# A change to a kernel

A Trainium2 kernel in Tile for eight cores. Each change is traced through the code before it is run; then its result is given, and at the end why.

## The inputs

From the reference program:

~~~python
D_MODEL = 1024
BATCH = 1
SEQ = 512
DEPTH = 1
N_META = 16
CHUNK = 128
PAD = CHUNK - N_META
RET_HEADS = 4
RET_DK = D_MODEL // RET_HEADS
RET_DV = 2 * RET_DK
SB_HEADS = D_MODEL // 64
SB_DH = 64
D_FF = -(-8 * D_MODEL // (3 * 256)) * 256
ROPE_BASE = 10000.0
NORM_EPS = 1e-6
GN_EPS = 1e-5
PROJ_SPLIT = (
    RET_HEADS * RET_DK,
    RET_HEADS * RET_DK,
    RET_HEADS * RET_DV,
    RET_HEADS * RET_DV,
    SB_HEADS * SB_DH,
    SB_HEADS * SB_DH,
    SB_HEADS * SB_DH,
    D_MODEL,
    D_MODEL,
)
PROJ_WIDTH = sum(PROJ_SPLIT)
kernel_name = "hybrid_retention_stickbreaking_block"
_drawn_inputs = setup_float32
def setup_float32(seed: int = 0) -> dict:
    key = jax.random.key(0)
    ks = jax.random.split(key, 12)
    f32 = jnp.float32
    nrm = lambda k, shape, fan: jax.random.normal(k, shape, f32) * (fan ** -0.5)
    gain = lambda k: 1.0 + 0.02 * jax.random.normal(k, (DEPTH, D_MODEL), f32)
    return {
        "x": jax.random.normal(ks[0], (BATCH, SEQ, D_MODEL), f32),
        "meta_tokens": jax.random.normal(ks[1], (N_META, D_MODEL), f32),
        "w_in": nrm(ks[2], (DEPTH, D_MODEL, PROJ_WIDTH), D_MODEL),
        "w_ret_out": nrm(ks[3], (DEPTH, RET_HEADS * RET_DV, D_MODEL), RET_HEADS * RET_DV),
        "w_sb_out": nrm(ks[4], (DEPTH, SB_HEADS * SB_DH, D_MODEL), SB_HEADS * SB_DH),
        "w_out": nrm(ks[5], (DEPTH, D_MODEL, D_MODEL), D_MODEL),
        "w_ffn_in": nrm(ks[6], (DEPTH, D_MODEL, 2 * D_FF), D_MODEL),
        "w_ffn_out": nrm(ks[7], (DEPTH, D_FF, D_MODEL), D_FF),
        "norm_mix_pre": gain(ks[8]),
        "norm_mix_post": gain(ks[9]),
        "norm_ffn_pre": gain(ks[10]),
        "norm_ffn_post": gain(ks[11]),
    }
def setup_float32(seed=0):
    import zlib
    import numpy as np
    out = dict(_drawn_inputs(seed))
    spreads = {}
    factors = {'norm_mix_post': 3.466, 'norm_ffn_pre': 3.518, 'norm_ffn_post': 4.904}
    for name, (base, spread) in spreads.items():
        noise = np.random.default_rng([zlib.crc32(name.encode()), seed]).standard_normal(out[name].shape)
        drawn = base * np.exp(spread * noise) if base else spread * noise
        out[name] = __import__('jax').numpy.asarray(drawn.astype(out[name].dtype))
    for name, factor in factors.items():
        out[name] = (out[name] * factor).astype(out[name].dtype)
    return out
def setup_inputs():
    return {k: jnp.asarray(v).astype(jnp.bfloat16) for k, v in setup_float32(0).items()}
~~~

## The kernel

This version passes the check below. Parts that the changes do not touch are left out, as marked.

~~~python
import numpy as np
import ml_dtypes
from concourse import mybir, bass
AF = mybir.ActivationFunctionType
ALU = mybir.AluOpType
BF = mybir.dt.bfloat16
F32 = mybir.dt.float32
ALL = [list(range(8))]
NEG = -1.0e30
def input_shard_spec():
    return {}
def _tables():
    bf = ml_dtypes.bfloat16
    half = 128
    inv = 10000.0 ** (-np.arange(half, dtype=np.float64) / half)
    pos = np.concatenate([np.arange(512) + 16, np.arange(16)]).astype(np.float64)
    ang = inv[:, None] * pos[None, :]
    rot = np.concatenate([np.cos(ang), np.sin(ang)], axis=1)
    decay = np.zeros((4, 128, 1024))
    s = np.arange(128)[:, None].astype(np.float64)
    t = np.arange(512)[None, :].astype(np.float64)
    for h in range(4):
        lg = np.log1p(-(2.0 ** (-5.0 - h)))
        decay[h, :, :512] = np.where(t >= s, np.exp(lg * np.maximum(t - s, 0)), 0.0) / 16.0
        decay[h, :16, 512:] = np.exp(lg * (16 + t - s[:16])) / 16.0
    i = np.arange(128)
    ident = np.eye(128)
# ... lines 28 to 38 stand in the diff
    rot_np, decay_np, mats_np = _tables()
    rot_d = nc.inline_tensor(rot_np, name="rot_tab")
    decay_d = nc.inline_tensor(decay_np, name="decay_tab")
    mats_d = nc.inline_tensor(mats_np, name="mats_tab")
    pid = nc.sync.partition_id()
    head = pid // 2
    x, meta = ins["x"], ins["meta_tokens"]
# ... lines 46 to 58 stand in the diff
            return ps.tile(list(shape), dt, name="bank", tag="bank")
# ... lines 60 to 69 stand in the diff
        nc.gpsimd.memset(xm[:], 0.0)
        nc.scalar.dma_start(out=xm[0:16, :], in_=meta[:, :])
        nc.scalar.dma_start(out=xm[32:48, :], in_=meta[:, :])
        ident, tri, nones, mask = (mats[:, i, :] for i in range(4))
        trim = mats[:64, 4, 0:64]
        nonem = (mats[:, 4, 64:128], mats[:, 5, 0:64])
        gpre = T([128, 8], BF, "gpre")
        nc.scalar.dma_start(out=gpre[:], in_=ins["norm_mix_pre"][0, :].rearrange("(k p) -> p k", p=128))
        def wload(name, col0, n, mult):
            t = T([128, 8, n], BF, name)
            load(out=t[:], in_=w_in[0, :, bass.ds(mult * n + col0, n)].rearrange("(k p) c -> p k c", p=128))
            return t
        w_sq = wload("w_sq", 6144, 128, pid)
        w_sk = wload("w_sk", 7168, 128, pid)
        w_sv = wload("w_sv", 8192, 128, pid)
        w_rk = wload("w_rk", 1024, 256, head)
        w_rq = wload("w_rq", 0, 256, head)
        rot = T([128, 2, 528], BF, "rot")
        load(out=rot[:], in_=rot_d[:, :].rearrange("p (a t) -> p a t", a=2))
        w_rv = wload("w_rv", 2048, 256, pid)
        dec = T([128, 2, 512], BF, "dec")
        load(out=dec[:], in_=decay_d[bass.ds(head, 1), :, :].rearrange("o p (a t) -> p (o a) t", a=2))
# ... lines 92 to 104 stand in the diff
        load(out=w_so[:], in_=ins["w_sb_out"][0].rearrange("(k p) c -> p k c", p=128))
        w_ro = T([128, 16, 1024], BF, "w_ro")
        for a in range(2):
            load(out=w_ro[:, 8 * a:8 * a + 8, :], in_=ins["w_ret_out"][0, 1024 * a:1024 * a + 1024, :].rearrange("(k p) c -> p k c", p=128))
        w_o = T([128, 8, 1024], BF, "w_o")
        load(out=w_o[:], in_=ins["w_out"][0, :, :].rearrange("(k p) c -> p k c", p=128))
        nhalf = T([128, 8], F32, "nhalf")
        nc.gpsimd.memset(nhalf[:], -0.5)
        hnT = T([128, 8, 560], BF, "hnT")
        junk = T([128, 1024], BF, "junk")
        junk2 = T([128, 1024], BF, "junk2")
        gpf = T([128, 8], F32, "gpf")
        nc.vector.tensor_copy(gpf[:], gpre[:])
        tiny = T([128, 1], F32, "tiny")
        nc.gpsimd.memset(tiny[:], 0.0)
# ... lines 120 to 123 left out
        pairm = T([128, 128], F32, "pairm")
        pts = [P((128, 2, 512), BF) for _ in range(4)]
        ptm = P((128, 8, 48), BF)
        def square(eng, src, p, c):
            if eng == "a":
                nc.scalar.activation(junk[:p], src, AF.Square, accum_out=ssq[:p, c:c + 1])
            else:
                nc.vector.scalar_tensor_tensor(junk2[:p], src, 1.0, src, op0=ALU.mult, op1=ALU.mult, accum_out=ssq[:p, c:c + 1])
        for c in range(4):
            for k in range(8):
                nc.tensor.transpose(pts[k // 2][:, k % 2, 128 * c:128 * c + 128], xs[:, c, 128 * k:128 * k + 128], ident)
        for k in range(8):
            nc.tensor.transpose(ptm[:, k, :], xm[:, 128 * k:128 * k + 128], ident[:48, :48])
        square("a", xs[:, 0, :], 128, 0)
        square("d", xs[:, 1, :], 128, 1)
        square("a", xs[:, 2, :], 128, 2)
        for k in range(8):
            if k % 2 == 0:
                nc.scalar.activation(hnT[:, k, 0:512], pts[k // 2][:, k % 2, :], AF.Copy, scale=gpf[:, k:k + 1])
            else:
                nc.vector.tensor_scalar(hnT[:, k, 0:512], pts[k // 2][:, k % 2, :], gpf[:, k:k + 1], None, op0=ALU.mult)
        square("d", xs[:, 3, :], 128, 3)
        square("a", xm[:], 48, 4)
# ... lines 147 to 152 stand in the diff
        nc.vector.tensor_scalar(ms5[:], ssq[:], 1.0 / 1024, 1e-6, op0=ALU.mult, op1=ALU.add)
        nc.gpsimd.tensor_tensor(rs5[:], ms5[:], nhalf[:, 0:5], op=ALU.pow)
        def projT(w, lo, with_meta=False):
            b = P()
            for k in range(8):
                nc.tensor.matmul(b[:], lhsT=w[:, k, lo:lo + 128], rhs=hnT[:, k, 0:512], start=k == 0, stop=k == 7)
            m = None
            if with_meta:
                m = P((128, 16))
                for k in range(8):
                    nc.tensor.matmul(m[:], lhsT=w[:, k, lo:lo + 128], rhs=hnT[:, k, 512:528], start=k == 0, stop=k == 7)
            return b, m
        def vproj(w, n, mm):
            per = 512 // n
            out = []
            for g in range(4 // per):
                b = P((128, per, n))
                for i in range(per):
                    c = g * per + i
                    for k in range(8):
                        nc.tensor.matmul(b[:, i, :], lhsT=hnT[:, k, 128 * c:128 * c + 128], rhs=w[:, k, :], start=k == 0, stop=k == 7)
                out.append(b)
            m = P((mm, n))
            for k in range(8):
                nc.tensor.matmul(m[:], lhsT=hnT[:, k, 512:512 + mm], rhs=w[:, k, :], start=k == 0, stop=k == 7)
            return out, m
        def pairproj(wa, wb):
            out = []
            for g in range(2):
                b = P((128, 4, 128))
                for i in range(4):
                    t0 = 64 * (4 * g + i)
                    for k in range(8):
                        for a, w in ((0, wa), (1, wb)):
                            nc.tensor.matmul(b[64 * a:64 * a + 64, i, :], lhsT=hnT[:, k, t0:t0 + 64], rhs=w(k), start=k == 0, stop=k == 7)
# ... lines 188 to 202 stand in the diff
        br = P()
        bk, m = projT(w_sk, 0, True)
        for c in range(4):
            nc.tensor.matmul(br[:, 128 * c:128 * c + 128], lhsT=rs5[:, c:c + 1].to_broadcast([128, 128]), rhs=identf[:], start=True, stop=True)
        brm = P((128, 16))
        nc.tensor.matmul(brm[:], lhsT=rs5[:16, 4:5].to_broadcast([16, 128]), rhs=identf[:16, :16], start=True, stop=True)
        nc.scalar.activation(rsb[:], br[:], AF.Copy)
        rsbm = T([128, 16], F32, "rsbm")
        nc.scalar.activation(rsbm[:], brm[:], AF.Copy)
        nc.vector.tensor_tensor(rsq[:], rs5[:], rs5[:], op=ALU.mult)
        sqT = T([128, 512], BF, "sqT")
        nc.vector.scalar_tensor_tensor(sqT[:], bq[:], 0.125, rsb[:], op0=ALU.mult, op1=ALU.mult)
        skT = T([128, 512], BF, "skT")
        nc.vector.tensor_tensor(skT[:], bk[:], rsb[:], op=ALU.mult)
        skm = T([128, 64], BF, "skm")
# ... lines 218 to 227 left out
        def q0(j):
            return max(j - 1, 0) * 128
        def nrow(j):
            return 16 if j == 0 else 128
# ... lines 232 to 234 left out
        spaT = T([128, 14, 512], BF, "spaT")
        sp, aT = spaT[:, 0:7, :], spaT[:, 7:14, :]
        def view(t, h, j, lo, hi):
            i, c = where[h, j]
            return t[:, i, c + lo - q0(j):c + hi - q0(j)]
        def zmm(group, tiles, final):
            todo = [(t, e) for t, i in zip(tiles, group) for e in banks[i]]
            todo.sort(key=lambda te: te[1][2])
            for t, (h, j, lo) in todo:
                n = 512 - q0(j)
                k0 = 128 * (j - 1)
                nc.tensor.matmul(t[:, lo:lo + n], lhsT=skT[64 * h:64 * h + 64, k0:k0 + 128], rhs=sqT[64 * h:64 * h + 64, q0(j):512], start=lo == 0, stop=False)
            for t, (h, j, lo) in todo:
                nc.tensor.matmul(t[:, lo:lo + 128], lhsT=ident, rhs=mask, start=False, stop=final and (lo > 0 or j != 2))
        def soft(group):
            tiles = [P() for _ in group]
            zmm(group, tiles, True)
            for t, i in zip(tiles, group):
                nc.scalar.activation(sp[:, i, 0:wide[i]], t[:, 0:wide[i]], AF.Softplus)
        def zmeta(stop):
# ... lines 255 to 263 stand in the diff
        r3 = T([128, 2, 512], BF, "r3")
        r2 = T([128, 2, 512], BF, "r2")
        r1 = T([128, 2, 512], BF, "r1")
        for h in range(2):
            for dst, j, src in ((r3, 3, None), (r2, 2, r3), (r1, 1, r2)):
                a0, a1 = q0(j), q0(j) + 128
                nc.vector.tensor_copy(dst[:, h, a0:a1], view(sp, h, j, a0, a1))
                other = view(sp, h, 4, 384, 512) if src is None else src[:, h, a1:512]
                nc.vector.tensor_tensor(dst[:, h, a1:512], view(sp, h, j, a1, 512), other, op=ALU.add)
        def attn(group):
            tiles = [P() for _ in group]
            zmm(group, tiles, False)
            for t, i in zip(tiles, group):
                for h, j, lo in banks[i]:
                    n = 512 - q0(j)
                    nc.tensor.matmul(t[:, lo:lo + n], lhsT=tri, rhs=sp[:, i, lo:lo + n], start=False, stop=j == 4)
                    if j < 4:
                        src, t0 = {1: (r2, 128), 2: (r3, 256), 3: (None, 384)}[j]
                        rhs = view(sp, h, 4, 384, 512) if src is None else src[:, h, t0:512]
                        nc.tensor.matmul(t[:, lo + t0 - q0(j):lo + n], lhsT=nones, rhs=rhs, start=False, stop=j != 2)
                nc.scalar.activation(aT[:, i, 0:wide[i]], t[:, 0:wide[i]], AF.Exp)
        def attn_meta():
            t = zmeta(False)
            nc.tensor.matmul(t[:64, :], lhsT=trim, rhs=sp[:64, 6, :], start=False, stop=False)
            for h in range(2):
                nc.tensor.matmul(t[:64, :], lhsT=nonem[h], rhs=r1[:, h, :], start=False, stop=h == 1)
            nc.scalar.activation(aT[:64, 6, :], t[:64, :], AF.Exp)
        kraw = T([128, 2, 528], BF, "kraw")
        qraw = T([128, 2, 512], BF, "qraw")
        def rkp(i):
            b, m = projT(w_rk, 128 * i, True)
            nc.scalar.activation(kraw[:, i, 0:512], b[:], AF.Copy)
            nc.vector.tensor_copy(kraw[:, i, 512:528], m[:])
        def rqp(i):
            b, _ = projT(w_rq, 128 * i)
            nc.scalar.activation(qraw[:, i, :], b[:], AF.Copy)
# ... lines 300 to 339 stand in the diff
        for j in (1, 2, 3, 4):
            for h in range(2):
                nc.tensor.matmul(yb[64 * h:64 * h + 64, q0(j):512], lhsT=sv[:, j, 64 * h:64 * h + 64],
# ... lines 343 to 369 stand in the diff
            bank = P((128, 2, 128))
            for ii in range(2):
# ... lines 372 to 523 stand in the diff
~~~

## The check

Each version is built for the chip and then run in the instruction-level simulator with its race detector on. The run must end, and the outputs must be finite and agree with the reference within bounds. A version can fail by a data race, a semaphore race, a deadlock, NaN or inf, wrong values, a read of memory that it has not written, or a refusal by the build. The simulator fills memory that was never written with NaN and refuses most reads of bytes that still belong to an earlier tile. Tile gives a tile its slot at its first write; tiles of one tag take their slots in the order in which the code first writes them, while other ready work may be reordered; a deadlock over slots is found when the kernel is built.

## Change 1, to the kernel above

~~~diff
--- before.py
+++ after.py
@@ -28,11 +28,12 @@
     tri = -(i[:, None] >= i[None, :]).astype(np.float64)
     ones = -np.ones((128, 128))
     mask = np.where(i[:, None] >= i[None, :], NEG, 0.0)
+    quad = (i[:, None] % 32 == i[None, :] % 32).astype(np.float64)
     pair = (i[:, None] % 64 == i[None, :] % 64).astype(np.float64)
     seg = lambda n: np.concatenate([np.full((n, 16), v) for v in (1, 0, 2, 0)], axis=1)
     trim = np.zeros((128, 64))
     trim[0:16, 0:16] = trim[32:48, 32:48] = tri[:16, :16]
-    mats = np.concatenate([ident, tri, ones, mask, trim, -1.0 * (seg(128) == 1), -1.0 * (seg(128) == 2), np.zeros((128, 64)), pair], axis=1)
+    mats = np.concatenate([ident, tri, ones, mask, trim, -1.0 * (seg(128) == 1), -1.0 * (seg(128) == 2), np.zeros((128, 64)), pair, quad], axis=1)
     return rot.astype(bf), decay.astype(bf), mats.astype(bf)
 def kernel(tc, ins, outs):
     nc = tc.nc
@@ -46,13 +47,13 @@
     w_in = ins["w_in"]
     import contextlib
     with contextlib.ExitStack() as es:
-        es.enter_context(tc.manual_schedule(engines={mybir.EngineType.PE, mybir.EngineType.Activation, mybir.EngineType.DVE, mybir.EngineType.Pool}))
+        es.enter_context(tc.manual_schedule(engines={mybir.EngineType.PE, mybir.EngineType.Activation, mybir.EngineType.DVE, mybir.EngineType.Pool, mybir.EngineType.SP}))
         pool = es.enter_context(tc.sbuf_pool(name="sb", bufs=1))
         ps = es.enter_context(tc.psum_pool(name="ps", bufs=8))
-        tags = {"rn": "w_sq", "th": "w_sq", "u": "w_sk", "sgx": "w_sk", "sgo": "w_sv", "gown": "xm", "qraw": "rsb", "hn2": "ysT", "res": "ysT", "h2T": "skT", "ysnd": "rot", "traw": "dec", "tg": "dec", "aall": "w_rv", "w_fo1": "w_ro", "ms_": "sqT", "mg": "skT", "uT": "graw", "xs": "t0", "h2all": "t0", "w_fo2": "w_so", "hnT": "t3", "rall": "t3",
-                "w_rk": "t4", "w_fa": "t4", "w_rq": "t5", "w_fb": "t5", "r1": "t6", "tha": "t6", "r2": "t7", "sa": "t7",
-                "r3": "t8", "act": "t8", "tmpp1": "junk2", "tmpp3": "junk2", "krc": "tb", "qrc": "tb",
-                "krs": "tc", "qrs": "tc", "kraw": "td", "h1": "td", "zz": "zz"}
+        tags = {"th": "w_sq", "u": "w_sk", "sgx": "w_sk", "sgo": "w_sv", "yc": "w_sq", "kraw": "td", "uT": "graw", "sbr": "ysT",
+                "xs": "t0", "h2allA": "t0", "h2allB": "t4", "w_rk": "t4", "w_rq": "t5", "aallA": "w_rv", "aallB": "w_rg", "w_fo1": "w_ro", "w_fo2": "w_so", "scr2": "hnT", "scr": "t5", "w_f": "spaT", "rallA": "t6", "rallB": "t7",
+                "r1": "t6", "r2": "t7", "actA": "r3", "krc": "tb", "qrc": "tb", "krs": "tc", "qrs": "tc", "ysnd": "rot",
+                "gt": "junk2", "msT": "sqT"}
         def T(shape, dt, name):
             return pool.tile(shape, dt, name=name, tag=tags.get(name, name))
         def P(shape=(128, 512), dt=F32):
@@ -60,10 +61,10 @@
         load = nc.sync.dma_start
         def after(ld, other):
             tc.add_manual_dep(ld.ins, other.ins.name, mybir.DependencyInfo(mybir.DependencyClass.Sync, mybir.DependencyReason.DATA), reason="load after exchange")
-        mats = T([128, 7, 128], BF, "mats")
+        mats = T([128, 8, 128], BF, "mats")
         xs = T([128, 4, 1024], BF, "xs")
         load(out=xs[:, 0, :], in_=x[0, 0:128, :])
-        nc.scalar.dma_start(out=mats[:], in_=mats_d[:, :].rearrange("p (a b) -> p a b", a=7))
+        nc.scalar.dma_start(out=mats[:], in_=mats_d[:, :].rearrange("p (a b) -> p a b", a=8))
         for c in range(1, 4):
             load(out=xs[:, c, :], in_=x[0, 128 * c:128 * (c + 1), :])
         xm = T([48, 1024], BF, "xm")
@@ -92,13 +93,16 @@
         w_rg = wload("w_rg", 4096, 256, pid)
         w_ga = wload("w_ga", 9216, 128, pid)
         w_gb = wload("w_gb", 10240, 128, pid)
-        xo = T([128, 512], BF, "xo")
-        gmp = T([128, 512], BF, "gmp")
-        gfp = T([128, 512], BF, "gfp")
+        xp = T([128, 512], BF, "xp")
         for h in range(2):
-            load(out=xo[64 * h:64 * h + 64, :], in_=x[0, bass.ds(pid * 64, 64), 512 * h:512 * h + 512])
-            load(out=gmp[64 * h:64 * h + 64, :], in_=ins["norm_mix_post"][0:1, 512 * h:512 * h + 512].to_broadcast([64, 512]))
-            load(out=gfp[64 * h:64 * h + 64, :], in_=ins["norm_ffn_post"][0:1, 512 * h:512 * h + 512].to_broadcast([64, 512]))
+            load(out=xp[64 * h:64 * h + 64, :], in_=x[0, bass.ds(pid * 64, 64), 512 * h:512 * h + 512])
+        xo = T([128, 2, 256], BF, "xo")
+        gmp = T([128, 256], BF, "gmp")
+        gfp = T([128, 256], BF, "gfp")
+        for q in range(4):
+            load(out=xo[32 * q:32 * q + 32, :, :], in_=x[0, bass.ds(pid * 64, 64), 256 * q:256 * q + 256].rearrange("(a t) c -> t a c", a=2))
+            load(out=gmp[32 * q:32 * q + 32, :], in_=ins["norm_mix_post"][0:1, 256 * q:256 * q + 256].to_broadcast([32, 256]))
+            load(out=gfp[32 * q:32 * q + 32, :], in_=ins["norm_ffn_post"][0:1, 256 * q:256 * q + 256].to_broadcast([32, 256]))
         gffn = T([128, 8], BF, "gffn")
         load(out=gffn[:], in_=ins["norm_ffn_pre"][0, :].rearrange("(k p) -> p k", p=128))
         w_so = T([128, 8, 1024], BF, "w_so")
@@ -147,6 +151,8 @@
         nc.vector.tensor_tensor(hnT[:, :, 512:560], ptm[:], gpre[:].unsqueeze(2).to_broadcast([128, 8, 48]), op=ALU.mult)
         nc.gpsimd.tensor_copy(identf[:], ident)
         nc.gpsimd.tensor_copy(pairm[:], mats[:, 6, :])
+        quadm = T([128, 128], F32, "quadm")
+        nc.gpsimd.tensor_copy(quadm[:], mats[:, 7, :])
         ms5 = T([128, 5], F32, "ms5")
         rs5 = T([128, 5], F32, "rs5")
         rsq = T([128, 5], F32, "rsq")
@@ -188,15 +194,15 @@
                 out.append(b)
             return out
         def exchange(cc, n, dst, src, **pattern):
-            i = cc.remote_dma_broadcast_einops(dst[:], src, remote_sem=cc.sems[n], **pattern)
-            cc.wait_inc(cc.sems[n], i, acquire=[dst[:]])
+            i = cc.remote_dma_broadcast_einops(dst, src, remote_sem=cc.sems[n], **pattern)
+            cc.wait_inc(cc.sems[n], i, acquire=[dst])
             return cc.last_trigger
         A2A = dict(rearrange="R p S f -> S p R f")
         ysall = T([128, 8, 64], BF, "ysall")
         gall = T([128, 8, 128], BF, "gall")
         yall = T([128, 8, 66], F32, "yall")
-        tall = T([128, 8, 128], BF, "tall")
-        cm1 = tc.collective(replica_groups=ALL, shared_outs=[ysall[:], gall[:], yall[:], tall[:]], sems=4)
+        tall = T([128, 8, 2, 64], BF, "tall")
+        cm1 = tc.collective(replica_groups=ALL, shared_outs=[ysall[:], gall[:], yall[:], tall[:].rearrange("p r g f -> p r (g f)")], sems=4)
         cc1 = cm1.__enter__()
         bq, _ = projT(w_sq, 0)
         rsb = T([128, 512], F32, "rsb")
@@ -255,9 +261,7 @@
             t = P()
             nc.tensor.matmul(t[:64, :], lhsT=skm[:], rhs=sqT[:], start=True, stop=stop)
             return t
-        soft((0, 1))
-        soft((2, 3))
-        soft((4, 5))
+        soft((0, 1, 2, 3, 4, 5))
         t = zmeta(True)
         nc.scalar.activation(sp[:64, 6, :], t[:64, :], AF.Softplus)
         nc.scalar.activation(tiny[:], tiny[:], AF.Exp)
@@ -300,40 +304,45 @@
         def rotate(raw, n, name):
             tcos = T([128, 2, n], BF, name + "c")
             tsin = T([128, 2, n], BF, name + "s")
-            o = T([128, 2, n], BF, name)
+            o = T([128, 2, 640 if n > 512 else n], BF, name)
+            if n > 512:
+                nc.gpsimd.memset(o[:, :, 528:640], 0.0)
             nc.vector.tensor_tensor(tcos[:], raw[:], rot[:, 0:1, 0:n].to_broadcast([128, 2, n]), op=ALU.mult)
             nc.vector.tensor_tensor(tsin[:], raw[:], rot[:, 1:2, 0:n].to_broadcast([128, 2, n]), op=ALU.mult)
-            nc.vector.tensor_tensor(o[:, 0, :], tcos[:, 0, :], tsin[:, 1, :], op=ALU.subtract)
-            nc.vector.tensor_tensor(o[:, 1, :], tcos[:, 1, :], tsin[:, 0, :], op=ALU.add)
+            nc.vector.tensor_tensor(o[:, 0, 0:n], tcos[:, 0, :], tsin[:, 1, :], op=ALU.subtract)
+            nc.vector.tensor_tensor(o[:, 1, 0:n], tcos[:, 1, :], tsin[:, 0, :], op=ALU.add)
             return o
+        sso, mso, rso, r2o, rho, c4o = (T([128, 1], F32, n) for n in ("sso", "mso", "rso", "r2o", "rho", "c4o"))
+        sq2 = T([128, 2], F32, "sq2")
+        csum = T([128, 2], F32, "csum")
+        nc.vector.scalar_tensor_tensor(junk2[:, 0:512], xp[:], 1.0, xp[:], op0=ALU.mult, op1=ALU.mult, accum_out=sso[:])
+        for a in range(2):
+            nc.vector.scalar_tensor_tensor(junk2[:, 0:256], xo[:, a, :], 1.0, xo[:, a, :], op0=ALU.mult, op1=ALU.mult, accum_out=sq2[:, a:a + 1])
+        def own_norm():
+            bo = P((128, 4))
+            nc.tensor.matmul(bo[:, 0:1], lhsT=pairm[:], rhs=sso[:], start=True, stop=True)
+            nc.tensor.matmul(bo[:, 2:4], lhsT=quadm[:], rhs=sq2[:], start=True, stop=True)
+            nc.vector.tensor_scalar(mso[:], bo[:, 0:1], 1.0 / 1024, 1e-6, op0=ALU.mult, op1=ALU.add)
+            nc.vector.tensor_scalar(csum[:], bo[:, 2:4], 1024e-6, None, op0=ALU.add)
+            nc.gpsimd.tensor_tensor(rso[:], mso[:], nhalf[:, 0:1], op=ALU.pow)
+            nc.vector.tensor_tensor(r2o[:], rso[:], rso[:], op=ALU.mult)
+            nc.vector.tensor_scalar(rho[:], rso[:], 0.5, None, op0=ALU.mult)
+            nc.vector.tensor_scalar(c4o[:], r2o[:], 4.0, None, op0=ALU.mult)
         rkp(0)
         rkp(1)
-        attn((0, 1))
         kr = rotate(kraw, 528, "kr")
+        attn((0, 1, 2, 3))
         rqp(0)
-        attn((2, 3))
-        rqp(1)
         attn((4, 5))
         attn_meta()
+        own_norm()
+        rqp(1)
         qr = rotate(qraw, 512, "qr")
-        sso = T([128, 1], F32, "sso")
-        mso = T([128, 1], F32, "mso")
-        rso = T([128, 1], F32, "rso")
-        r2o = T([128, 1], F32, "r2o")
-        rho = T([128, 1], F32, "rho")
-        c4o = T([128, 1], F32, "c4o")
-        nc.vector.scalar_tensor_tensor(junk2[:, 0:512], xo[:], 1.0, xo[:], op0=ALU.mult, op1=ALU.mult, accum_out=sso[:])
-        bo = P((128, 1))
-        nc.tensor.matmul(bo[:], lhsT=pairm[:], rhs=sso[:], start=True, stop=True)
-        nc.vector.tensor_scalar(mso[:], bo[:], 1.0 / 1024, 1e-6, op0=ALU.mult, op1=ALU.add)
-        nc.gpsimd.tensor_tensor(rso[:], mso[:], nhalf[:, 0:1], op=ALU.pow)
-        nc.vector.tensor_tensor(r2o[:], rso[:], rso[:], op=ALU.mult)
-        nc.vector.tensor_scalar(rho[:], rso[:], 0.5, None, op0=ALU.mult)
-        nc.vector.tensor_scalar(c4o[:], r2o[:], 4.0, None, op0=ALU.mult)
         rv = T([128, 5, 256], BF, "rv")
         bvs, m = vproj(w_rv, 256, 16)
         for g in range(2):
             nc.vector.tensor_copy(rv[:, 1 + 2 * g:3 + 2 * g, :], bvs[g][:])
+        nc.gpsimd.memset(rv[:, 0, :], 0.0)
         nc.vector.tensor_copy(rv[:16, 0, :], m[:])
         yb = P()
         nc.tensor.matmul(yb[:], lhsT=sv[:64, 0, :], rhs=aT[:64, 6, :], start=True, stop=False)
@@ -343,27 +352,24 @@
                                  rhs=view(aT, h, j, q0(j), 512), start=False, stop=j == 4)
         ysT = T([128, 512], BF, "ysT")
         nc.vector.tensor_copy(ysT[:], yb[:])
-        exchange(cc1, 0, ysall, ysT[:].rearrange("p (s f) -> p s f", s=8), **A2A)
+        exchange(cc1, 0, ysall[:], ysT[:].rearrange("p (s f) -> p s f", s=8), **A2A)
         graw = T([128, 8, 128], BF, "graw")
         for g, b in enumerate(pairproj(lambda k: w_rg[:, k, 0:128], lambda k: w_rg[:, k, 128:256])):
             nc.scalar.activation(graw[:, 4 * g:4 * g + 4, :], b[:], AF.Copy)
-        exchange(cc1, 1, gall, graw[:], **A2A)
-        th = T([128, 8, 128], BF, "th")
-        sgx = T([128, 8, 128], BF, "sgx")
-        sgo = T([128, 8, 128], BF, "sgo")
+        exchange(cc1, 1, gall[:], graw[:], **A2A)
         slot = {0: (0, 0), 1: (1, 0), 2: (2, 0), 4: (2, 384), 3: (3, 0)}
         sc = T([128, 4, 512], BF, "sc")
         for bk in range(4):
             bank = P()
             for j in (jj for jj in (0, 1, 2, 4, 3) if slot[jj][0] == bk):
-                lo, n, r = slot[j][1], 512 - q0(j), nrow(j)
+                lo, n = slot[j][1], 512 - q0(j)
                 k0 = 512 if j == 0 else 128 * (j - 1)
                 for i in range(2):
-                    nc.tensor.matmul(bank[:r, lo:lo + n], lhsT=kr[:, i, k0:k0 + r], rhs=qr[:, i, q0(j):512], start=i == 0, stop=i == 1)
+                    nc.tensor.matmul(bank[:, lo:lo + n], lhsT=kr[:, i, k0:k0 + 128], rhs=qr[:, i, q0(j):512], start=i == 0, stop=i == 1)
             for j in (jj for jj in (0, 1, 2, 4, 3) if slot[jj][0] == bk):
-                lo, n, r = slot[j][1], 512 - q0(j), nrow(j)
-                d = dec[:16, 1, :] if j == 0 else dec[:, 0, 0:n]
-                nc.vector.scalar_tensor_tensor(sc[:r, bk, lo:lo + n], bank[:r, lo:lo + n], rsq[:r, (j + 4) % 5:(j + 4) % 5 + 1], d, op0=ALU.mult, op1=ALU.mult)
+                lo, n = slot[j][1], 512 - q0(j)
+                d = dec[:, 1, :] if j == 0 else dec[:, 0, 0:n]
+                nc.vector.scalar_tensor_tensor(sc[:, bk, lo:lo + n], bank[:, lo:lo + n], rsq[:, (j + 4) % 5:(j + 4) % 5 + 1], d, op0=ALU.mult, op1=ALU.mult)
         ysnd = T([128, 8, 66], F32, "ysnd")
         ysv = ysnd[:].rearrange("p s f -> p (s f)").bitcast(BF).rearrange("p (s f) -> p s f", s=8)
         for g in range(4):
@@ -372,152 +378,222 @@
                 b8 = 2 * g + ii
                 last = b8 // 2 + 1
                 for j in range(last + 1):
-                    r = nrow(j)
                     lo = slot[j][1] + 64 * b8 - q0(j)
                     for e in range(2):
-                        nc.tensor.matmul(bank[64 * e:64 * e + 64, ii, :], lhsT=sc[:r, slot[j][0], lo:lo + 64], rhs=rv[:r, j, 128 * e:128 * e + 128], start=j == 0, stop=j == last)
+                        nc.tensor.matmul(bank[64 * e:64 * e + 64, ii, :], lhsT=sc[:, slot[j][0], lo:lo + 64], rhs=rv[:, j, 128 * e:128 * e + 128], start=j == 0, stop=j == last)
             for ii in range(2):
                 b8 = 2 * g + ii
                 st = ysnd[:, b8, 64:66]
                 nc.vector.tensor_scalar(ysv[:, b8, 0:128], bank[:, ii, :], 1.0, 0.0, op0=ALU.mult, op1=ALU.add, accum_out=st[:, 0:1])
                 nc.scalar.activation(junk[:, 0:128], bank[:, ii, :], AF.Square, accum_out=st[:, 1:2])
         yav = yall[:].rearrange("p s f -> p (s f)").bitcast(BF).rearrange("p (s f) -> p s f", s=8)
-        y_sent = exchange(cc1, 2, yall, ysnd[:], **A2A)
-        w_fa = T([128, 8, 352], BF, "w_fa")
-        after(load(out=w_fa[:], in_=ins["w_ffn_in"][0, :, bass.ds(pid * 352, 352)].rearrange("(k p) c -> p k c", p=128)), y_sent)
-        w_fb = T([128, 8, 352], BF, "w_fb")
-        after(load(out=w_fb[:], in_=ins["w_ffn_in"][0, :, bass.ds(pid * 352 + 2816, 352)].rearrange("(k p) c -> p k c", p=128)), y_sent)
+        y_sent = exchange(cc1, 2, yall[:], ysnd[:], **A2A)
+        w_f = T([128, 2, 8, 352], BF, "w_f")
+        w_fa, w_fb = w_f[:, 0], w_f[:, 1]
+        after(load(out=w_fa, in_=ins["w_ffn_in"][0, :, bass.ds(pid * 352, 352)].rearrange("(k p) c -> p k c", p=128)), y_sent)
+        after(load(out=w_fb, in_=ins["w_ffn_in"][0, :, bass.ds(pid * 352 + 2816, 352)].rearrange("(k p) c -> p k c", p=128)), y_sent)
         w_fo = []
         wf = ins["w_ffn_out"][0].rearrange("(r q) c -> q r c", q=352)
+        th = T([128, 8, 128], BF, "th")
+        sgx = T([128, 8, 128], BF, "sgx")
+        sgo = T([128, 8, 128], BF, "sgo")
         nc.scalar.activation(th[:], gall[:], AF.Tanh, scale=rho[:, 0:1])
         nc.vector.tensor_scalar(sgx[:], gall[:], r2o[:, 0:1], None, op0=ALU.mult)
         nc.vector.scalar_tensor_tensor(sgo[:], th[:], 1.0, sgx[:], op0=ALU.add, op1=ALU.mult)
-        traw = T([128, 8, 128], BF, "traw")
-        for g, b in enumerate(pairproj(lambda k: w_ga[:, k, :], lambda k: w_gb[:, k, :])):
-            nc.scalar.activation(traw[:, 4 * g:4 * g + 4, :], b[:], AF.Copy)
-        t_sent = exchange(cc1, 3, tall, traw[:], **A2A)
-        cm1.__exit__(None, None, None)
-        gown = T([128, 2, 4, 128], BF, "gown")
-        load(out=gown[64:128, 0], in_=tall[0:64, 4:8, :])
-        load(out=gown[0:64, 1], in_=tall[64:128, 0:4, :])
-        w_fo.append(T([128, 8, 1024], BF, "w_fo0"))
-        after(load(out=w_fo[0][:], in_=wf[0:128]), t_sent)
+        traw = T([128, 8, 2, 64], BF, "traw")
+        gt = T([128, 512], F32, "gt")
+        bg, _ = projT(w_ga, 0)
+        nc.vector.tensor_tensor(gt[:], bg[:], rsb[:], op=ALU.mult)
+        nc.scalar.activation(traw[:, :, 0, :], gt[:].rearrange("p (s f) -> p s f", s=8), AF.Tanh, scale=0.5)
         bst = P((128, 4, 2))
-        stv = yall[:, :, 64:66]
+        stv = yall[:, :, 64:66].rearrange("p (h q) f -> p q h f", q=2)
         for q in range(2):
-            nc.tensor.matmul(bst[:], lhsT=pairm[:], rhs=stv.rearrange("p (h q) f -> p q h f", q=2)[:, q], start=q == 0, stop=q == 1)
+            nc.tensor.matmul(bst[:], lhsT=pairm[:], rhs=stv[:, q], start=q == 0, stop=q == 1)
         mv = T([128, 4, 2], F32, "mv")
         m2 = T([128, 4], F32, "m2")
         var = T([128, 4], F32, "var")
         v4 = T([128, 4], F32, "v4")
         rs4 = T([128, 4], F32, "rs4")
+        yc = T([128, 8, 128], BF, "yc")
+        u = T([128, 8, 128], BF, "u")
         nc.vector.tensor_scalar(mv[:], bst[:], 1.0 / 512, None, op0=ALU.mult)
-        nc.vector.tensor_tensor(m2[:], mv[:, :, 0], mv[:, :, 0], op=ALU.mult)
-        nc.vector.tensor_tensor(var[:], mv[:, :, 1], m2[:], op=ALU.subtract)
-        nc.vector.tensor_scalar(var[:], var[:], 0.0, None, op0=ALU.max)
-        nc.vector.tensor_scalar(v4[:], var[:], c4o[:, 0:1], 4e-5, op0=ALU.mult, op1=ALU.add)
+        nc.vector.scalar_tensor_tensor(m2[:], mv[:, :, 0], c4o[:, 0:1], mv[:, :, 0], op0=ALU.mult, op1=ALU.mult)
+        nc.vector.scalar_tensor_tensor(var[:], mv[:, :, 1], c4o[:, 0:1], m2[:], op0=ALU.mult, op1=ALU.subtract)
+        nc.vector.tensor_scalar(v4[:], var[:], 0.0, 4e-5, op0=ALU.max, op1=ALU.add)
         nc.gpsimd.tensor_tensor(rs4[:], v4[:], nhalf[:, 0:4], op=ALU.pow)
-        nc.gpsimd.tensor_copy(gown[0:64, 0], tall[0:64, 0:4, :])
-        nc.gpsimd.tensor_copy(gown[64:128, 1], tall[64:128, 4:8, :])
-        h2all = T([128, 8, 8, 64], BF, "h2all")
-        aall = T([128, 8, 3, 64], BF, "aall")
-        rall = T([128, 8, 512], BF, "rall")
-        cm2 = tc.collective(replica_groups=ALL, shared_outs=[h2all[:], aall[:], rall[:]], sems=3)
-        cc2 = cm2.__enter__()
+        bgb, _ = projT(w_gb, 0)
+        for h in range(4):
+            nc.vector.scalar_tensor_tensor(yc[:, 2 * h:2 * h + 2, :], yav[:, 2 * h:2 * h + 2, 0:128], mv[:, h, 0:1], sgo[:, 2 * h:2 * h + 2, :], op0=ALU.subtract, op1=ALU.mult)
         bs = P()
         for r in range(8):
             for h in range(2):
                 nc.tensor.matmul(bs[64 * h:64 * h + 64, :], lhsT=ysall[:, r, :], rhs=w_so[:, r, 512 * h:512 * h + 512], start=r == 0, stop=r == 7)
-        rn = T([128, 8, 128], BF, "rn")
-        u = T([128, 8, 128], BF, "u")
+        for h in range(2):
+            nc.vector.tensor_scalar(u[:, 2 * h:2 * h + 2, :], yc[:, 2 * h:2 * h + 2, :], rs4[:, h:h + 1], None, op0=ALU.mult)
+            nc.scalar.activation(u[:, 2 * h + 4:2 * h + 6, :], yc[:, 2 * h + 4:2 * h + 6, :], AF.Copy, scale=rs4[:, h + 2:h + 3])
+        nc.vector.tensor_tensor(gt[:], bgb[:], rsb[:], op=ALU.mult)
+        nc.scalar.activation(traw[:, :, 1, :], gt[:].rearrange("p (s f) -> p s f", s=8), AF.Tanh, scale=0.5)
+        t_sent = exchange(cc1, 3, tall[:].rearrange("p r g f -> p r (g f)"), traw[:].rearrange("p s g f -> p s (g f)"), **A2A)
+        cm1.__exit__(None, None, None)
+        h2all, aall, rall = [], [], []
+        for n in "AB":
+            h2all.append(T([128, 8, 8, 32], BF, "h2all" + n))
+            aall.append(T([128, 8, 3, 32], BF, "aall" + n))
+            rall.append(T([128, 8, 256], BF, "rall" + n))
+        cm2 = tc.collective(replica_groups=ALL, shared_outs=[t[:] for t in h2all + aall + rall], sems=6)
+        cc2 = cm2.__enter__()
+        w_fo.append(T([128, 8, 1024], BF, "w_fo0"))
+        after(load(out=w_fo[0][:], in_=wf[0:128]), t_sent)
         pt = P((128, 8, 128), BF)
         uT = T([128, 8, 128], BF, "uT")
-        for h in range(4):
-            nc.vector.tensor_scalar(rn[:, 2 * h:2 * h + 2, :], yav[:, 2 * h:2 * h + 2, 0:128], mv[:, h, 0:1], rs4[:, h:h + 1], op0=ALU.subtract, op1=ALU.mult)
-            nc.vector.tensor_tensor(u[:, 2 * h:2 * h + 2, :], rn[:, 2 * h:2 * h + 2, :], sgo[:, 2 * h:2 * h + 2, :], op=ALU.mult)
-            for r in (2 * h, 2 * h + 1):
-                nc.tensor.transpose(pt[:, r, :], u[:, r, :], ident)
-            if h == 1:
-                nc.scalar.activation(uT[:, 0:4, :], pt[:, 0:4, :], AF.Copy)
-        nc.vector.tensor_copy(uT[:, 4:8, :], pt[:, 4:8, :])
-        tg = T([128, 2, 512], BF, "tg")
-        nc.scalar.activation(tg[:], gown[:].rearrange("p a r f -> p a (r f)"), AF.Tanh, scale=rho[:, 0:1])
-        ms_ = T([128, 512], BF, "ms_")
-        nc.vector.scalar_tensor_tensor(ms_[:], tg[:, 1, :], 1.0, bs[:], op0=ALU.add, op1=ALU.mult)
-        br = P()
-        for k in range(16):
-            for h in range(2):
-                nc.tensor.matmul(br[64 * h:64 * h + 64, :], lhsT=uT[:, k // 2, 64 * (k % 2):64 * (k % 2) + 64], rhs=w_ro[:, k, 512 * h:512 * h + 512], start=k == 0, stop=k == 15)
-        mr_ = T([128, 512], BF, "mr_")
-        mg = T([128, 512], BF, "mg")
-        nc.vector.scalar_tensor_tensor(mr_[:], tg[:, 0, :], 1.0, br[:], op0=ALU.add, op1=ALU.mult)
-        nc.vector.tensor_tensor(mg[:], mr_[:], ms_[:], op=ALU.add)
-        pt = P((128, 4, 128), BF)
+        for r in range(8):
+            nc.tensor.transpose(pt[:, r, :], u[:, r, :], ident)
+        nc.vector.tensor_copy(uT[:, 0:4, :], pt[:, 0:4, :])
+        nc.scalar.activation(uT[:, 4:8, :], pt[:, 4:8, :], AF.Copy)
+        sbr = T([128, 512], BF, "sbr")
+        nc.scalar.activation(sbr[:], bs[:], AF.Copy)
+        pts_ = P((128, 4, 128), BF)
+        msT = T([128, 8, 64], BF, "msT")
         for j in range(4):
-            nc.tensor.transpose(pt[:, j, :], mg[:, 128 * j:128 * j + 128], ident)
-        mT = T([128, 4, 128], BF, "mT")
-        nc.vector.tensor_copy(mT[:], pt[:])
-        def pair_rstd(src, eps, tag):
-            ss = T([128, 1], F32, "ss" + tag)
-            ms = T([128, 1], F32, "mm" + tag)
-            rs = T([128, 1], F32, "rs" + tag)
-            nc.scalar.activation(junk[:, :512], src, AF.Square, accum_out=ss[:])
-            b = P((128, 1))
-            nc.tensor.matmul(b[:], lhsT=pairm[:], rhs=ss[:], start=True, stop=True)
-            nc.vector.tensor_scalar(ms[:], b[:], 1.0 / 1024, eps, op0=ALU.mult, op1=ALU.add)
-            nc.gpsimd.tensor_tensor(rs[:], ms[:], nhalf[:, 0:1], op=ALU.pow)
-            return rs
-        def post(src, g, resid, out, tag):
-            tmp = T([128, 512], F32, "tmp" + tag)
-            rs = pair_rstd(src, 4e-6, tag)
-            nc.vector.scalar_tensor_tensor(tmp[:], src, rs[:, 0:1], g, op0=ALU.mult, op1=ALU.mult)
-            nc.vector.tensor_tensor(out, tmp[:], resid, op=ALU.add)
-        bm = P()
-        for r in range(8):
-            for h in range(2):
-                nc.tensor.matmul(bm[64 * h:64 * h + 64, :], lhsT=mT[:, r % 4, 64 * (r // 4):64 * (r // 4) + 64], rhs=w_o[:, r, 512 * h:512 * h + 512], start=r == 0, stop=r == 7)
-        h1 = T([128, 512], F32, "h1")
-        post(bm[:], gmp[:], xo[:], h1[:], "p1")
-        rs2 = pair_rstd(h1[:], 1e-6, "p2")
-        hn2 = T([128, 512], BF, "hn2")
-        nc.vector.tensor_scalar(hn2[:], h1[:], rs2[:, 0:1], None, op0=ALU.mult)
-        pt = P((128, 4, 128), BF)
-        for j in range(4):
-            nc.tensor.transpose(pt[:, j, :], hn2[:, 128 * j:128 * j + 128], ident)
-        h2T = T([128, 2, 4, 64], BF, "h2T")
-        nc.vector.tensor_tensor(h2T[:].rearrange("p h j t -> p j h t"), pt[:].rearrange("p j (h t) -> p j h t", h=2),
-                                gffn[:].rearrange("p (h j) -> p j h", h=2).unsqueeze(3).to_broadcast([128, 4, 2, 64]), op=ALU.mult)
-        h2_sent = exchange(cc2, 0, h2all, h2T[:].rearrange("p h j t -> p (h j) t"), repeat="R p k f -> S p R k f")
+            nc.tensor.transpose(pts_[:, j, :], sbr[:, 128 * j:128 * j + 128], ident)
+        for h in range(2):
+            nc.vector.scalar_tensor_tensor(msT[:, 4 * h:4 * h + 4, :], tall[:, 4 * h:4 * h + 4, 1, :], 1.0, pts_[:, :, 64 * h:64 * h + 64], op0=ALU.add, op1=ALU.mult)
+        scr = T([128, 8, 256], BF, "scr")
+        scr2 = T([128, 16, 256], BF, "scr2")
+        def ro_part(b, a, ks):
+            for k in ks:
+                for q in range(4):
+                    nc.tensor.matmul(b[32 * q:32 * q + 32, :], lhsT=uT[:, k // 2, 64 * (k % 2) + 32 * a:64 * (k % 2) + 32 * a + 32],
+                                     rhs=w_ro[:, k, 256 * q:256 * q + 256], start=k == 0, stop=k == 15, tile_position=(0, 32 * q))
+        def merge(b, a, n):
+            rb = scr[:, a, :]
+            nc.scalar.activation(rb, b[:], AF.Copy)
+            pt = P((128, 2, 128), BF)
+            for j in range(2):
+                nc.tensor.transpose(pt[:, j, :], rb[:, 128 * j:128 * j + 128], ident)
+            mr = scr[:, 2 + a, :].rearrange("p (k t) -> p k t", t=32)
+            mT = scr[:, 4 + a, :].rearrange("p (k t) -> p k t", t=32)
+            for j in range(2):
+                nc.vector.scalar_tensor_tensor(mr.rearrange("p (q j) t -> p j q t", j=2)[:, j], tall[:, :, 0, 32 * a:32 * a + 32].rearrange("p (q j) t -> p j q t", j=2)[:, j], 1.0,
+                                               pt[:, j, :].rearrange("p (q t) -> p q t", q=4), op0=ALU.add, op1=ALU.mult)
+            nc.vector.tensor_tensor(mT, mr, msT[:, :, 32 * a:32 * a + 32], op=ALU.add)
+            return mT
+        def wo(mT):
+            b = P((128, 256))
+            for k in range(8):
+                for q in range(4):
+                    nc.tensor.matmul(b[32 * q:32 * q + 32, :], lhsT=mT[:, k, :], rhs=w_o[:, k, 256 * q:256 * q + 256], start=k == 0, stop=k == 7, tile_position=(0, 32 * q))
+            return b
+        class Half:
+            def __init__(self, a):
+                self.a, self.n = a, "AB"[a]
+                self.st = T([128, 3], F32, "st" + self.n)
+                self.tmp = T([128, 256], F32, "tmp" + self.n)
+                self.h1 = T([128, 256], F32, "h1" + self.n)
+                self.sm = [T([128, 1], F32, f"sm{i}{self.n}") for i in range(7)]
+            def sums(self, b):
+                nc.scalar.activation(junk[:, 0:256], b[:], AF.Square, accum_out=self.st[:, 0:1])
+                nc.vector.tensor_tensor(self.tmp[:], b[:], gmp[:], op=ALU.mult)
+                nc.scalar.activation(junk[:, 256:512], self.tmp[:], AF.Square, accum_out=self.st[:, 1:2])
+                nc.vector.scalar_tensor_tensor(junk2[:, 0:256], self.tmp[:], 2.0, xo[:, self.a, :], op0=ALU.mult, op1=ALU.mult, accum_out=self.st[:, 2:3])
+            def quad(self):
+                self.q = P((128, 3))
+                nc.tensor.matmul(self.q[:], lhsT=quadm[:], rhs=self.st[:], start=True, stop=True)
+            def rstd(self):
+                nc.vector.tensor_scalar(self.sm[0][:], self.q[:, 0:1], 1.0 / 1024, 4e-6, op0=ALU.mult, op1=ALU.add)
+                nc.gpsimd.tensor_tensor(self.sm[1][:], self.sm[0][:], nhalf[:, 0:1], op=ALU.pow)
+            def second(self):
+                rs = self.sm[1][:, 0:1]
+                nc.vector.scalar_tensor_tensor(self.sm[2][:], self.q[:, 1:2], rs, self.q[:, 2:3], op0=ALU.mult, op1=ALU.add)
+                nc.vector.scalar_tensor_tensor(self.sm[3][:], self.sm[2][:], rs, csum[:, self.a:self.a + 1], op0=ALU.mult, op1=ALU.add)
+                nc.vector.tensor_scalar(self.sm[4][:], self.sm[3][:], 1.0 / 1024, 1e-6, op0=ALU.mult, op1=ALU.max)
+                nc.gpsimd.tensor_tensor(self.sm[5][:], self.sm[4][:], nhalf[:, 0:1], op=ALU.pow)
+                nc.vector.scalar_tensor_tensor(self.h1[:], self.tmp[:], rs, xo[:, self.a, :], op0=ALU.mult, op1=ALU.add)
+            def normed(self):
+                self.hn = scr[:, 6 + self.a, :]
+                nc.vector.tensor_scalar(self.hn, self.h1[:], self.sm[5][:, 0:1], None, op0=ALU.mult)
+            def spread(self):
+                pt = P((128, 2, 128), BF)
+                for j in range(2):
+                    nc.tensor.transpose(pt[:, j, :], self.hn[:, 128 * j:128 * j + 128], ident)
+                h2T = scr2[:, self.a, :].rearrange("p (k t) -> p k t", t=32)
+                for j in range(2):
+                    nc.vector.tensor_tensor(h2T.rearrange("p (q j) t -> p j q t", j=2)[:, j], pt[:, j, :].rearrange("p (q t) -> p q t", q=4),
+                                            gffn[:].rearrange("p (q j) -> p j q", j=2)[:, j].unsqueeze(2).to_broadcast([128, 4, 32]), op=ALU.mult)
+                return exchange(cc2, self.a, h2all[self.a][:], h2T, repeat="R p k f -> S p R k f")
+            def ffn(self, b3):
+                if b3 == 0:
+                    self.act = T([128, 3, 256], BF, "act" + self.n)
+                    self.tha, self.sa = scr2[:, 4 + 3 * self.a:7 + 3 * self.a, :], scr2[:, 10 + 3 * self.a:13 + 3 * self.a, :]
+                    nc.gpsimd.memset(self.act[96:128, 2, :], 0.0)
+                n = 128 if b3 < 2 else 96
+                b = P((128, 2, 256))
+                for i, w in enumerate((w_fa, w_fb)):
+                    for k in range(8):
+                        nc.tensor.matmul(b[:n, i, :], lhsT=w[:, k, 128 * b3:128 * b3 + n], rhs=h2all[self.a][:, :, k, :], start=k == 0, stop=k == 7)
+                nc.scalar.activation(self.tha[:n, b3, :], b[:n, 0, :], AF.Tanh, scale=0.5)
+                nc.vector.scalar_tensor_tensor(self.sa[:n, b3, :], self.tha[:n, b3, :], 1.0, b[:n, 0, :], op0=ALU.add, op1=ALU.mult)
+                nc.vector.tensor_tensor(self.act[:n, b3, :], self.sa[:n, b3, :], b[:n, 1, :], op=ALU.mult)
+                if b3 == 2:
+                    exchange(cc2, 2 + self.a, aall[self.a][:], self.act[:].rearrange("p b (s f) -> p b s f", s=8), rearrange="R p b S f -> S p R b f")
+            def ffn_out(self):
+                self.fo = P((128, 256))
+                for b3 in range(3):
+                    n = 128 if b3 < 2 else 96
+                    for r in range(8):
+                        for q in range(4):
+                            nc.tensor.matmul(self.fo[32 * q:32 * q + 32, :], lhsT=aall[self.a][:n, r, b3, :], rhs=w_fo[b3][:n, r, 256 * q:256 * q + 256],
+                                             start=r == 0 and b3 == 0, stop=r == 7 and b3 == 2, tile_position=(0, 32 * q))
+            def last_sums(self):
+                nc.scalar.activation(junk[:, 0:256], self.fo[:], AF.Square, accum_out=self.st[:, 0:1])
+                nc.vector.tensor_tensor(self.tmp[:], self.fo[:], gfp[:], op=ALU.mult)
+            def last(self):
+                self.q = P((128, 1))
+                nc.tensor.matmul(self.q[:], lhsT=quadm[:], rhs=self.st[:, 0:1], start=True, stop=True)
+                self.rstd()
+                res = scr2[:, 2 + self.a, :]
+                nc.vector.scalar_tensor_tensor(res, self.tmp[:], self.sm[1][:, 0:1], self.h1[:], op0=ALU.mult, op1=ALU.add)
+                exchange(cc2, 4 + self.a, rall[self.a][:], res, repeat="R p f -> S p R f")
+            def store(self):
+                ov = outs[0][0].rearrange("(r a t) (q c) -> a q t r c", a=2, t=32, q=4)[self.a]
+                for q in range(4):
+                    (nc.sync if q % 2 == 0 else nc.scalar).dma_start(out=ov[q], in_=rall[self.a][32 * q:32 * q + 32, :, :])
+        A, B = Half(0), Half(1)
+        bA = P((128, 256))
+        bB = P((128, 256))
+        ro_part(bA, 0, range(16))
+        ro_part(bB, 1, range(8))
+        mA = merge(bA, 0, "A")
+        ro_part(bB, 1, range(8, 16))
+        wA = wo(mA)
+        mB = merge(bB, 1, "B")
+        A.sums(wA)
+        wB = wo(mB)
+        A.quad()
+        A.rstd()
+        B.sums(wB)
+        A.second()
+        B.quad()
+        B.rstd()
+        A.normed()
+        hA = A.spread()
         w_fo.append(T([128, 8, 1024], BF, "w_fo1"))
-        after(load(out=w_fo[1][:], in_=wf[128:256]), h2_sent)
+        after(load(out=w_fo[1][:], in_=wf[128:256]), hA)
+        B.second()
+        B.normed()
+        hB = B.spread()
         w_fo.append(T([128, 8, 1024], BF, "w_fo2"))
-        after(load(out=w_fo[2][:96], in_=wf[256:352]), h2_sent)
-        act = T([128, 3, 512], BF, "act")
-        tha = T([128, 3, 512], BF, "tha")
-        sa = T([128, 3, 512], BF, "sa")
-        nc.gpsimd.memset(act[96:128, 2, :], 0.0)
+        after(load(out=w_fo[2][:96], in_=wf[256:352]), hB)
         for b3 in range(3):
-            n = 128 if b3 < 2 else 96
-            ba = P()
-            bb = P()
-            for w, b in ((w_fa, ba), (w_fb, bb)):
-                for k in range(8):
-                    nc.tensor.matmul(b[:n, :], lhsT=w[:, k, 128 * b3:128 * b3 + n], rhs=h2all[:, :, k, :], start=k == 0, stop=k == 7)
-            nc.scalar.activation(tha[:n, b3, :], ba[:n, :], AF.Tanh, scale=0.5)
-            nc.vector.scalar_tensor_tensor(sa[:n, b3, :], tha[:n, b3, :], 1.0, ba[:n, :], op0=ALU.add, op1=ALU.mult)
-            nc.vector.tensor_tensor(act[:n, b3, :], sa[:n, b3, :], bb[:n, :], op=ALU.mult)
-        exchange(cc2, 1, aall, act[:].rearrange("p b (s f) -> p b s f", s=8), rearrange="R p b S f -> S p R b f")
-        bf_ = P()
+            A.ffn(b3)
         for b3 in range(3):
-            n = 128 if b3 < 2 else 96
-            for r in range(8):
-                for h in range(2):
-                    nc.tensor.matmul(bf_[64 * h:64 * h + 64, :], lhsT=aall[:n, r, b3, :], rhs=w_fo[b3][:n, r, 512 * h:512 * h + 512],
-                                     start=r == 0 and b3 == 0, stop=r == 7 and b3 == 2)
-        res = T([128, 512], BF, "res")
-        post(bf_[:], gfp[:], h1[:], res[:], "p3")
-        exchange(cc2, 2, rall, res[:], repeat="R p f -> S p R f")
+            B.ffn(b3)
+        A.ffn_out()
+        A.last_sums()
+        A.last()
+        B.ffn_out()
+        A.store()
+        B.last_sums()
+        B.last()
         cm2.__exit__(None, None, None)
-        ov = outs[0][0].rearrange("(r t) (h c) -> h t r c", t=64, h=2)
-        for h in range(2):
-            (nc.sync if h == 0 else nc.scalar).dma_start(out=ov[h], in_=rall[64 * h:64 * h + 64, :, :])
+        B.store()
~~~

### Trace

1. Hunks in order.
- Tables: `quad` is added and `mats` becomes 8 x 128.
- Schedule: SP joins the manual engines. The `tags` map is rewritten. New shares include `gt` on `junk2`, `scr` on `t5`, `scr2` on `hnT`, `w_f` on `spaT`, `rallA/B` on `t6/t7`, `actA` on `r3`, and `yc` on `w_sq`.
- Loads: `xp` is new; `xo`, `gmp`, `gfp` are laid out in quarters of 32 partitions.
- `quadm` is added, `exchange` takes APs, and `tall` is split by gate.
- Softplus runs in one group of six. `kr` is padded to 640 columns. `own_norm` is added, the attn/rqp order changes, and `rv[:, 0]` is zeroed.
- Scores use all 128 rows for j = 0.
- The tail after `y_sent` is rewritten as two `Half` objects, with six semaphores in `cm2`.

2. Tables and `mats`: the list now holds ident, tri, ones, mask, trim plus seg1 (128 columns), seg2 plus zeros (128), pair and quad. That makes 8 x 128 = 1024 columns, matching `a=8`. Index 6 is pair and 7 is quad.

3. Padded retention rows. For j = 0 the stationary slice is `kr[:, i, 512:640]`. Columns 512..527 come from `rotate`, and 528..639 from `nc.gpsimd.memset(o[:, :, 528:640], 0.0)`. The multiplier `rsq[:, 4]` is now read on 128 partitions. It derives from `ms5[:]`, computed from the whole of `ssq[:]` already in the passing version; the `ssq` initialisation is in left-out lines. `dec[:, 1, :]` is loaded whole, with zeros below row 16. `rv[:, 0, :]` is memset before rows 0..15 are written. Rows 16..127 of the product are therefore zero.

4. PSUM in `soft((0, 1, 2, 3, 4, 5))`: six banks of eight. `zmm` sorts by `lo`, so the first writes go to tiles 0..5 in order. Their Softplus reads follow and depend on no later tile. `attn` with four tiles is lighter. In `own_norm`, `bo[:, 0:1]` and `bo[:, 2:4]` are disjoint single matmuls. The second start clears bits, not data, as the Trainium skill's PSUM page states, and column 1 is never read.

5. Gate values: `gt = bg * rsb`, then Tanh with scale 0.5. The old form applied `rho` = 0.5 times rstd after the exchange, so the argument is the same. `tall[:, r, g, t]` now has channels on partitions. `msT[:, 4h + j, :]` takes `pts_[:, j, 64h:64h+64]`, which is block k = 4h + j. That order agrees with `w_o[:, k]`.

6. Tag pairs, each with one buffer, since `pool` has `bufs=1`.
- `th` then `yc` on `w_sq`: the last read of `th` is `sgo`, before the first write of `yc`.
- `sgx` then `u` on `w_sk`: `sgx` is also finished at `sgo`.
- `w_f` on `spaT`: 11264 bytes within 14336. The last reader of `aT` is the `yb` group, before `y_sent`.
- `scr2` on `hnT`: 8192 within 8960, and `projT(w_gb, 0)` is the last reader of `hnT`. Its B slices reach `scr2[:, 13:16]`, inside 16.
- `w_fo1` on `w_ro`: all `ro_part` calls precede the load.
- `sbr` on `ysT`: the exchange of `ysT` is long issued and does not depend on `sbr`.

7. The remaining pair is `gt` and `junk2`. `junk2 = T([128, 1024], BF, "junk2")` gets tag `tags.get("junk2", "junk2")`, which is `junk2`. `gt = T([128, 512], F32, "gt")` gets the same tag from `"gt": "junk2"`. Both are 2048 bytes, so size is no obstacle. Which accesses of `junk2` come after the first write of `gt`?

8. The early accesses are `square("d", ...)` and the `xp`/`xo` sums before `own_norm`, all ahead of `gt`. The first write of `gt` is `nc.vector.tensor_tensor(gt[:], bg[:], rsb[:], op=ALU.mult)`, in the block before `bst`. Much later, `Half.sums` has `nc.vector.scalar_tensor_tensor(junk2[:, 0:256], self.tmp[:], 2.0, xo[:, self.a, :], ...)`. This is the original Python object `junk2`, not a new tile, and no `T(...)` rebinds the name. It is reached from both `A.sums(wA)` and `B.sums(wB)`.

9. Slot timeline for tag `junk2`: `junk2` takes the only slot at `square("d", xs[:, 1, :], 128, 1)`. Its release depends on every accessor, and the last one is in `B.sums`. `gt` needs that release before its first write.
The DVE order is manual, so `gt`'s write comes before `A.sums` on the same queue. Even without that order a data chain closes the loop: `gt` feeds `traw`, `traw` feeds the exchange into `tall`, `tall` feeds `merge`, that gives `mT`, `wo` reads it, and `sums` reads the result. So `gt` waits for `sums` and `sums` waits for `gt`. No schedule breaks this cycle.

10. Was this already present in the old version? There `tmpp1` and `tmpp3` shared `junk2`, but `pair_rstd` wrote its scratch to `junk`. The last use of `junk2` was the `sso` sum, before `tmpp1`. The cycle comes from the new `junk2` write in `sums` combined with `gt`.

11. SBUF space, in bytes. Weights including `w_fo0` come to 6144 + 16384 + 4096 + 65536 + 16384 = 108544. `xs`, `xm`, `mats`, `rot`, `dec` come to 16448. `hnT`, `spaT`, `r3`, `t6`, `t7` come to 33536.
The `cm1` outputs are 7232. `kraw`, `qraw`, `tb`, `tc`, `kr`, `qr`, `rv` are 15552. `sc`, `graw`, `ysT`, `traw` are 9216. The scratch pair, `rsb`, `sqT` and `skT` are 8192. Own rows are 3072, half tiles 4096 and `actB` 1536. The fp32 matrices, `sv` and small tiles are about 4.2 KB.
The sum is near 211650, against about 212,800. It appears to fit narrowly; `sv` and some small tiles stand in left-out lines, so this is not exact.

12. Remaining places. `tile_position=(0, 32 * q)` matches outputs at partitions 32q with M = 32. The Pool operations all work on SBUF. Each `exchange` in `cm2` uses its own semaphore index, 0..5. The `act[96:128, 2, :]` memset covers the rows that the third block leaves unwritten. None of these shows a fault.

13. Weighing: the single-slot cycle between `gt` and `junk2` holds on every schedule and would be met while the build allocates slots. The narrow space margin is only a possible refusal. The forecast is a deadlock over slots found at build.

Verdict before the run: it deadlocks (chance of passing: 7 in 100).

### Result

The version deadlocked.

~~~text
concourse.bass_interp.DeadlockException: Deadlock detected!
Tile gt_851 (needed by I-861, InstTensorTensor from kernel.py::406) is waiting for a slot of tag 'junk2' of pool 'sb' (bufs=1); all of that tag's slots are held by junk2_170.
If the tiles on a line above must be live at the same time, raise bufs= for their tag or give some of them another tag.
~~~

## Trying a fix

Steps 7 to 9 found this fault: `gt_851`, needed by I-861 at line 406, waits for the one slot of tag 'junk2', held by `junk2_170`. A repair must end `junk2` before `gt`; columns 512..767 of `junk` are free scratch and cost no space.

~~~diff
--- before.py
+++ after.py
@@ -496,5 +496,5 @@
                 nc.vector.tensor_tensor(self.tmp[:], b[:], gmp[:], op=ALU.mult)
                 nc.scalar.activation(junk[:, 256:512], self.tmp[:], AF.Square, accum_out=self.st[:, 1:2])
-                nc.vector.scalar_tensor_tensor(junk2[:, 0:256], self.tmp[:], 2.0, xo[:, self.a, :], op0=ALU.mult, op1=ALU.mult, accum_out=self.st[:, 2:3])
+                nc.vector.scalar_tensor_tensor(junk[:, 512:768], self.tmp[:], 2.0, xo[:, self.a, :], op0=ALU.mult, op1=ALU.mult, accum_out=self.st[:, 2:3])
             def quad(self):
                 self.q = P((128, 3))
~~~

The last printed access of `junk2` becomes the `xo` sum, which precedes `gt` on the same manual queue, so the slot is released. `junk` shares its tag with no other tile, and the Squares in `sums` use columns 0..511 only. No bytes are added. The risk is a second fault that the build stop hid: a bank order or a value in the rewritten tail. None shows in the printed lines. Chance of passing: 72 in 100.

The patched version was refused by the build.

~~~text
ValueError: I-1192: both tensor inputs of this Vector instruction are in PSUM, and the engine takes the second as zeros. Copy one of them to SBUF first
I-1192 was traced at kernel.py:507
~~~

### A second try, on top of the first

The first fault is gone: the slot message no longer appears, and another fault that it hid now shows. The build refuses I-1192, traced at line 507, because both tensor inputs of a Vector instruction are in PSUM. `self.q` is `P((128, 3))`, a PSUM bank. `second` passes `self.q[:, 1:2]` and `self.q[:, 2:3]` as the two tensor inputs of the write to `self.sm[2]`, and `rs` is only a pointer scalar. Change 1 brought in that line. One repair is to supply one of the columns from SBUF. `self.sm[3]` is SBUF and is written only by the next instruction, so it can hold a copy of column 2 until then, with no new tile. `sums`, `merge`, `msT`, `ffn` and `own_norm` each give at most one PSUM tensor, and so does every other printed Vector instruction, so no other printed line needs it.

~~~diff
--- before.py
+++ after.py
@@ -505,5 +505,6 @@
             def second(self):
                 rs = self.sm[1][:, 0:1]
-                nc.vector.scalar_tensor_tensor(self.sm[2][:], self.q[:, 1:2], rs, self.q[:, 2:3], op0=ALU.mult, op1=ALU.add)
+                nc.vector.tensor_copy(self.sm[3][:], self.q[:, 2:3])
+                nc.vector.scalar_tensor_tensor(self.sm[2][:], self.q[:, 1:2], rs, self.sm[3][:], op0=ALU.mult, op1=ALU.add)
                 nc.vector.scalar_tensor_tensor(self.sm[3][:], self.sm[2][:], rs, csum[:, self.a:self.a + 1], op0=ALU.mult, op1=ALU.add)
                 nc.vector.tensor_scalar(self.sm[4][:], self.sm[3][:], 1.0 / 1024, 1e-6, op0=ALU.mult, op1=ALU.max)
~~~

The Vector instruction now has one PSUM tensor and one SBUF tensor, and the value is the same fp32 number. `self.sm[3]` is read before the following instruction rewrites it, both on one engine, and Tile tracks that dependency. No bytes and no bank are added. What remains is a further fault in the tail traced after line 507, a race, or wrong values. The index orders of `spread`, `ffn` and `store` agree on recount, so a pass is more likely than not. Chance of passing: 73 in 100.

The patched version passed the check.

The run confirms both cures together: one-slot order and PSUM inputs; the patched version was not run on a chip. It gives up no part of the change. Neither edit was passed alone. Corrections: try 1's "A repair must end `junk2` before `gt`" is false, since a separate tag or slot for `gt` also breaks the wait. "None shows in the printed lines" is false: `second` showed two PSUM inputs.

## Why change 1 failed

The deciding rule, one slot held until its tile's last access, comes from the code (`bufs=1`, one tag) and the message. In the older kernel `tmpp1` and `tmpp3` shared this tag safely, because the last use of `junk2` was the `sso` sum before them.

The second fault has its own rule: the Trainium skill's PSUM page allows a VectorE instruction one tensor input from PSUM and says that a second reads as zeros.

On a chip. The build stops while the instructions are being ordered, so no program exists and nothing reaches a chip.

The trace in hindsight. Steps 8 and 9 decided it: the late `junk2` write and the chain from `gt` back to it.

Step 12 is false as a list of the "Remaining places": it leaves out `second`, whose two inputs from `self.q` made the build refuse the first try.

Step 7 is false at "The remaining pair": `h2allA` on `xs`, `aallB` on `w_rg` and `actA` on `r3`, among others, were not checked. The patched version keeps these shares and passed.

The byte terms in step 11 recount correctly, but `sv` and small tiles rest on left-out lines. The patched version settles that margin, since its two edits add no tile and it was built. Step 3 left the `ssq` initialisation open.

To carry over. When a change puts a new tile on the tag of a long-lived scratch tile in a one-slot pool, find the scratch tile's accesses in the whole changed kernel and check that none of them depends, directly or through other instructions, on the new tile, and that none follows the new tile's first write in a manually ordered queue. When a change adds a VectorE instruction that reads PSUM, or moves an operand of one into PSUM, count the PSUM tensor inputs of that instruction.
